# A change to a kernel

A Trainium2 kernel in raw Bass. Each change is traced through the code before it is run; then its result is given, and at the end why.

## The inputs

From the reference program:

~~~python
D_MODEL = 1024
BATCH = 1
SEQ = 512
DEPTH = 1
DEC_BATCH = 8
DEC_SEQ = 8
PAST_LEN = 2048
PAGE_SIZE = 128
N_HEADS = 8
HEAD_DIM = 128
HD_ATT = N_HEADS * HEAD_DIM
ATT_SCALE = HEAD_DIM ** -0.5
N_IDX_HEADS = 8
IDX_DIM = 64
IDX_SCALE = IDX_DIM ** -0.5 * N_IDX_HEADS ** -0.5
TOPK_MAX = 256
Q_BLOCK = 32
N_BUCKETS = 32
MAX_DISTANCE = 128
CHUNK = 128
SG_GROUPS = 8
SG_GROUP_DIM = 128
D_SG = SG_GROUPS * SG_GROUP_DIM
D_FF = 2816
CONV_W = 3
EPS = 1e-6
IN_SPLIT_SIZES = (HD_ATT, HD_ATT, HD_ATT, N_IDX_HEADS * IDX_DIM, N_IDX_HEADS, IDX_DIM, D_SG, D_SG, D_MODEL, D_MODEL)
W_IN_COLS = sum(IN_SPLIT_SIZES)
kernel_name = 'hybrid_dsa_gmlp_convffn_step'
_drawn_inputs = setup_inputs
def setup_inputs(seed: int = 0) -> dict:
    key = jax.random.key(seed)
    ks = jax.random.split(key, 24)
    f32 = jnp.float32
    n_pages = PAST_LEN // PAGE_SIZE
    n_used = DEC_BATCH * n_pages
    n_phys = n_used + n_used // 4
    def nrm(k, shape, scale=1.0):
        return jax.random.normal(k, shape, f32) * scale
    page_table = jax.random.permutation(ks[6], n_phys)[:n_used].reshape(DEC_BATCH, n_pages).astype(jnp.int32)
    return {
        'x_prompt': nrm(ks[0], (BATCH, SEQ, D_MODEL)),
        'x_sample': nrm(ks[1], (DEC_BATCH, DEC_SEQ, D_MODEL)),
        'cache_k': nrm(ks[2], (DEPTH, n_phys, PAGE_SIZE, N_HEADS, HEAD_DIM)),
        'cache_v': nrm(ks[3], (DEPTH, n_phys, PAGE_SIZE, N_HEADS, HEAD_DIM)),
        'cache_idx_k': nrm(ks[4], (DEPTH, n_phys, PAGE_SIZE, IDX_DIM)),
        'state_ffn_conv': nrm(ks[5], (DEPTH, DEC_BATCH, CONV_W - 1, 2 * D_FF)),
        'page_table': page_table,
        'rel_bias': nrm(ks[7], (N_BUCKETS, N_HEADS), 0.5),
        'norm_mix_g': 1.0 + nrm(ks[8], (DEPTH, D_MODEL), 0.05),
        'w_in': nrm(ks[9], (DEPTH, D_MODEL, W_IN_COLS), D_MODEL ** -0.5),
        'sg_norm_g': 1.0 + nrm(ks[10], (DEPTH, D_SG), 0.05),
        'sg_w_s': nrm(ks[11], (DEPTH, SG_GROUPS, CHUNK, CHUNK), CHUNK ** -0.5),
        'sg_b': 1.0 + nrm(ks[12], (DEPTH, SG_GROUPS, CHUNK), 0.05),
        'w_branch_a': nrm(ks[13], (DEPTH, HD_ATT, D_MODEL), HD_ATT ** -0.5),
        'w_branch_b': nrm(ks[14], (DEPTH, D_SG, D_MODEL), D_SG ** -0.5),
        'w_out': nrm(ks[15], (DEPTH, D_MODEL, D_MODEL), D_MODEL ** -0.5),
        'norm_ffn_g': 1.0 + nrm(ks[16], (DEPTH, D_MODEL), 0.05),
        'w_up': nrm(ks[17], (DEPTH, D_MODEL, 2 * D_FF), D_MODEL ** -0.5),
        'ffn_conv_w': nrm(ks[18], (DEPTH, CONV_W, 2 * D_FF), CONV_W ** -0.5),
        'ffn_conv_b': nrm(ks[19], (DEPTH, 2 * D_FF), 0.01),
        'w_down': nrm(ks[20], (DEPTH, D_FF, D_MODEL), D_FF ** -0.5),
        'norm_final_g': 1.0 + nrm(ks[21], (D_MODEL,), 0.05),
    }
def setup_inputs(seed=0):
    import zlib
    import numpy as np
    out = dict(_drawn_inputs(seed))
    spreads = {}
    factors = {'sg_b': 3.138, 'ffn_conv_b': 8.0}
    for name, (base, spread) in spreads.items():
        noise = np.random.default_rng([zlib.crc32(name.encode()), seed]).standard_normal(out[name].shape)
        drawn = base * np.exp(spread * noise) if base else spread * noise
        out[name] = jnp.asarray(drawn.astype(out[name].dtype))
    for name, factor in factors.items():
        out[name] = (out[name] * factor).astype(out[name].dtype)
    return out
~~~

## The kernel

This version passes the check below. Parts that the changes do not touch are left out, as marked.

~~~python
import math
from contextlib import ExitStack
import numpy as np
import concourse.bass as bass
from concourse import mybir
F32 = mybir.dt.float32
F32R = mybir.dt.float32r
I32 = mybir.dt.int32
ALU = mybir.AluOpType
ACT = mybir.ActivationFunctionType
AX_X = mybir.AxisListType.X
P = 128
D = 1024
KT = D // P
TP = 512
NB_, NS = 8, 8
TS = NB_ * NS
T = TP + TS
HALF = T // 2
R = 5
H, HD = 8, 128
IDX = 64
PAGE, NPAGES = 128, 16
PAST = PAGE * NPAGES
NKEY = PAST + NS
NPG = NPAGES + 1
NCOL = NPG * PAGE
HKEY = PAST // 2 + NS
FF = 2816
FB = FF // P
TOPK_P, TOPK_S = 128, 256
EPS = 1e-6
ATT_SCALE = HD ** -0.5
IDX_SCALE = IDX ** -0.5 * 8 ** -0.5
NEG = -float(2 ** 120)
MARK = -3.4028234663852886e38
ARENA = 16512
BIASW = 384
COL = dict(q=0, k=1024, v=2048, iq=3072, iw=3584, ik=3592, su=3656, sv=4680, ga=5704, gb=6728)
SP_OFF = [0, 128, 384, 768]
SP_COLS = 1280
_CONST = [('ident', 128), ('newcausal', 8), ('newblock', 64), ('caus', 128), ('bd', 64), ('rep', 64),
          ('swap', 128), ('dup', 128), ('selp', 512), ('selT', 256), ('hmask', 8), ('bucket', BIASW), ('lane', 8)]
KEPT = 6
# ... lines 45 to 48 left out
NCONST = _at
NKEPT = sum(w for _, w in _CONST[:KEPT])
def shape_constants():
    c = np.zeros((P, NCONST), np.float32)
    def put(name, a):
        o, w = COFF[name]
        a = np.asarray(a, np.float32).reshape(a.shape[0], -1)
        c[:a.shape[0], o:o + w] = a
# ... lines 57 to 74 left out
    put('newcausal', np.where(t[None, :] <= np.tile(t, 2 * NB_)[:, None], 0.0, NEG))
    b = np.repeat(np.arange(NB_), NS)
    put('newblock', np.tile(np.where(b[:, None] == b[None, :], 0.0, NEG), (2, 1)))
# ... lines 78 to 80 left out
    put('rep', (t[:, None] == np.tile(t, NB_)[None, :]).astype(np.float32))
# ... lines 82 to 87 left out
    put('lane', np.tile(2 * (i % 32)[:, None], (1, 8)))
    return c
def hybrid_kernel(nc, x_prompt, x_sample, cache_k, cache_v, cache_idx_k, state_ffn_conv, page_table, rel_bias,
# ... lines 91 to 95 left out
    bias_scr = nc.dram_tensor("bias_scratch", (P, H, BIASW), F32, kind="Internal").ap()
    mask_scr = nc.dram_tensor("mask_scratch", (TS, NCOL), F32, kind="Internal").ap()
    sv_scr = nc.dram_tensor("sv_scratch", (R, P, D), F32, kind="Internal").ap()
    side_scr = {k: nc.dram_tensor(f"{k}_scratch", (P, KT, T), F32, kind="Internal").ap() for k in ('ga', 'gb', 'su')}
    x_scr = [nc.dram_tensor(f"x_scratch{i}", (P, KT, T), F32, kind="Internal").ap() for i in range(2)]
    class Singles:
        def __init__(self, banks):
            self.banks, self.fills, self.slots = banks, 0, {}
        def add(self, *name):
            self.slots[name] = (self.fills, self.fills % self.banks, self.fills // self.banks)
            self.fills += 1
    class Pairs:
        def __init__(self):
            self.uses, self.at, self.slots = [0, 0], 0, {}
        def add(self, *name, at=None):
            at = self.at if at is None else at
            self.slots[name] = (at, self.uses[at])
            self.uses[at] += 1
            self.at = 1 - at
    single, pair = Singles(4), Pairs()
    def rows(*cs):
        return [('sv', c, r) for c in cs for r in range(R)]
    side = ([('ga', c) for c in range(8)] + [('gb', c) for c in range(4)] + rows(0, 1)
            + [('gb', c) for c in range(4, 8)] + [('su', c) for c in range(6)] + rows(2, 3)
            + [('su', c) for c in range(6, 8)])
    side_at, todo = {}, list(side)
    def steps(tile):
        return KT if tile[0] == 'sv' else 2 * KT
# ... lines 124 to 128 left out
    def quota(place):
        if place[0] == 'V':
            return 2 if place[3] % (4 if place[1] == 0 else 2) == 1 else 1
        if place[0] == 'K':
            return 4 + place[3]
        return {'start': 32, 'softmax': 16, 'end': 16}[place[0]]
# ... lines 135 to 173 left out
    single.add('s1n')
    pair.add('ssn', at=0)
    for c in range(8):
        pair.add('k', c)
    for r in range(R):
        for q in range(2):
            single.add('kt', r, q)
    for c in range(4):
        for r in range(R):
            pair.add('v', c, r)
    for r in range(4):
        single.add('pl', 0, r)
    for h in range(H + 1):
        if h < H:
            if h + 1 < H:
                for r in range(4):
                    single.add('pl', h + 1, r)
        if h:
            single.add('pv', h - 1)
        if h < H:
            for r in range(4):
                single.add('pt', h, r)
    for place in places:
        for tile, first, _ in part_at[place]:
            if first == 0:
                pair.add(*tile)
    for G in range(2):
        single.add('kl', G, NPAGES)
# ... lines 202 to 210 left out
    for c in range(8):
        pair.add('wa', c)
    single.add('w', 0)
    single.add('w', 1)
# ... lines 215 to 237 left out
    NW, NH = 3, 2
    chunks, slot_value, chunk_list = {}, [0] * NW, []
    def add_chunk(name, loads, last_tile):
        n = len(chunk_list)
        slot_value[n % NW] += 16 * loads
        chunks[name] = (n, slot_value[n % NW])
        chunk_list.append((name, last_tile))
# ... lines 245 to 263 left out
    DOWN = [(0, 0), (1, 0), (0, 1), (1, 1)] + [(c, kh) for c in range(2, 8) for kh in range(2)]
# ... lines 265 to 267 left out
    with ctx:
        def at(name, off, words, dt=F32, rows=P):
            return nc.alloc_sbuf_tensor_at(name, [rows, words], dt, offset=ARENA + 4 * off)
        def blocks(a, n):
            return a.rearrange("p (n c) -> p n c", n=n)
        BLK = KT * T
# ... lines 274 to 288 left out
        ST = at("ST", o_st, 120)
        VT = at("VT", o_vt, 200)
        ones = at("ones", o_ones, P)
        PTAB = at("PTAB", o_ptab, NB_ * NPAGES, I32, 1)
        CST = at("CST", o_cst, NCONST)
        NBr = blocks(at("NBr", o_nbr, 272)[:, :], 2)
        W = [at(f"W{i}", o_w + 2048 * i, 2048) for i in range(NW)]
        WL = [at(f"WL{i}", o_w + 2048 * i, 2048, F32R) for i in range(NW)]
        WH = [at(f"WH{i}", o_wh + 2048 * i, 2048, F32R) for i in range(NH)]
        R1 = at("R1", o_r1, 9728)
        R2 = at("R2", o_r2, 4608)
        SR = at("SR", o_sr, NCOL)
        R3 = at("R3", o_r3, 7424)
        RB = at("RB", o_rb, 2048)
        IKWT = blocks(at("IKWT", o_ikw, 360)[:, :], 5)
        IWS = blocks(at("IWS", o_ikw + 360, 40)[:, :], 5)
        KROW = at("KROW", o_ikw + 400, 32, I32)
        PROW = at("PROW", o_rb, 32, I32)
        class Act:
            def __init__(self, name, hi, lo, n=KT):
                self.whole = blocks(at(name, lo, n * T)[:, :], n)
                self.hi = blocks(at(name + "_hi", hi, n * T, F32R)[:, :], n)
                self.lo = blocks(at(name + "_lo", lo, n * T, F32R)[:, :], n)
            def hi_block(self, k):
                return self.hi[:, k, :]
            def lo_block(self, k):
                return self.lo[:, k, :]
            def whole_block(self, k):
                return self.whole[:, k, :]
# ... lines 318 to 322 left out
        GAT = blocks(at("GAT", o_xl, BLK)[:, :], KT)
        GBT = blocks(at("GBT", o_xh, BLK)[:, :], KT)
# ... lines 325 to 327 left out
        SQ = [blocks(at(f"SQ{i}", o, BLK)[:, :], KT) for i, o in enumerate((o_xh, o_r1, o_x))]
        YN = SQ[2]
        xT = [xT0, xT1, xT2]
        oaT, obT, mT = oa.whole, ob.whole, mg.whole
        NG = 18
        GA = [[at(f"G{i}{s}", o, 2 * T * n, d) for i, (o, n) in enumerate(((o_r1, NG), (o_xh, FB - NG)))]
              for s, d in (("", F32), ("_hilo", F32R))]
        o_conv = o_r1 + 2 * T * NG
        CV = at("CV", o_conv, 4752)
        RSF = at("RSF", o_conv + 4752, T)
        STH = at("STH", o_tmp, 1496)
        STG = at("STG", o_tmp, 2 * T)
        KNEW = blocks(STG[:, 128:640], H)
        stage = [STG[:, T * i:T * i + T] for i in range(2)]
        def gated(f, part):
            g, i = (0, f) if f < NG else (1, f - NG)
            return GA[1][g][:, 2 * T * i + T * part:2 * T * i + T * part + T]
        def gated_whole(f):
            g, i = (0, f) if f < NG else (1, f - NG)
            return GA[0][g][:, 2 * T * i + T:2 * T * i + 2 * T]
        def const(name, rows=P):
            o, w = COFF[name]
            return CST[0:rows, o:o + w]
        ident = const('ident')
        XL = blocks(R1[:, 0:5120], 5)
        BV = blocks(R1[:, 5120:8192], H)
        RBB = blocks(R1[0:32, 8192:9216], H)
        VR = blocks(R1[:, 9216:9472], 2)
        RBT = R1[0:32, 9472:9480]
        iqT = blocks(R2[:, 0:2304], 4)
        IKW = R2[:, 2304:2880]
        IKPAD = blocks(R2[:, 2880:3904], 2)
        MS = R3[:, 0:SP_COLS]
        IQB = blocks(R3[:, 1280:1792], 4)
        IQSW = blocks(R3[:, 1792:2048], 4)
        IKN = [R3[:, 2048 + 512 * i:2560 + 512 * i].rearrange("p (j a d) -> p j a d", j=4, a=2) for i in range(4)]
        IKT = [R3[:, 4096 + 512 * i:4608 + 512 * i] for i in range(2)]
        RL = [R3[:, 5120 + 512 * i:5632 + 512 * i] for i in range(2)]
        RL2 = [R3[:, 6144 + 512 * i:6656 + 512 * i] for i in range(2)]
        SWM = blocks(R3[:, 7168:7424], 4)
        IKNEW = blocks(ST[:, 0:32], 4)
        RLN = ST[:, 32:64]
        TMP32 = blocks(ST[:, 64:96], 4)
        IWC = ST[:, 96:100]
        MAX8P = ST[:, 100:108]
        M8 = ST[TS:P, 16:24]
        EDGE, ABOVE, EQUAL, ALLOWED, SECOND = (ST[:, i:i + 1] for i in range(5))
        RS = [SR[:, 0:T], RSF[:, :], RSF[:, :]]
        S, S1 = SR[:, 0:HKEY], SR[:, NCOL - HKEY:NCOL]
        MASK = SR[:, 0:NCOL - 1024]
        BEST, OTHER = STG[:, 640:896], STG[:, 896:1152]
        BT = blocks(RB[:, 0:2048], H)
        qT = blocks(R2[:, :], H)
        V = blocks(R1[:, 0:4096], 4)
        kT = blocks(R1[:, 4096:8704], H)
        Vn = R1[:, 8704:9728]
        MB = R3[:, 1280:2560]
        L = [R3[:, 2560 + 1280 * i:3840 + 1280 * i] for i in range(2)]
        PT = blocks(R3[:, 5120:7168], 4)
        KO = [R3[:, 5120 + 1024 * i:6144 + 1024 * i] for i in range(2)]
        ring = [R1[:, 1024 * i:1024 * i + 1024] for i in range(8)]
        LS = blocks(R2[:, 0:2 * NCOL], 2)
        OS = [blocks(R2[:, 256 * i:256 * i + 256], 2) for i in range(2)]
        MG = SR
        QN = blocks(R1[:, 8192:8704], H)
        NBd = [R2[:, 4352:4608], at("NBd1", o_ikw, 256)[:, :]]
        PTs = R3[:, 0:2 * NCOL].rearrange("p (g k c) -> p g k c", g=2, k=NPG)
        QB = R3[:, 4352:6400].rearrange("p (g h j c) -> p g h j c", g=2, h=H, j=4)
        kTn = blocks(R3[:, 6400:7424], H)
        KH = [R1[:, 2048 * i:2048 * i + 2048] for i in range(4)]
        KTB = [blocks(a, 2) for a in (RB[:, 0:2048], R3[:, 0:2048], R3[:, 2048:4096])]
        SV = blocks(R1[:, 4608:9728], 5)
        SG = R3[:, 0:1024]
        SB = blocks(R3[:, 1024:2048], 8)
        WS = blocks(R3[:, 2048:3072], 8)
        WT = blocks(R3[:, 3072:4096], 8)
        BD = blocks(R3[0:TS, 4096:4608], 8)
        TMPS = [SR[:, 576 * i:576 * i + 576] for i in range(2)]
        JUNK = SR[:, 1152:2176]
        HPb = [[CV[:, 594 * (2 * i + k):594 * (2 * i + k) + 594] for k in range(2)] for i in range(2)]
        CB = [[CV[:, 2376 + 592 * (2 * i + k):2968 + 592 * (2 * i + k)] for k in range(2)] for i in range(2)]
        SRAW = blocks(R1[:, 5760:6528], 6)
        STT_ = STH[:, 0:704]
        HCP = STH[:, 704:792]
        HCS = STH[:, 792:1496]
        CO = blocks(RB[:, 0:896], 7)
        YO = blocks(R1[:, 0:1024 * R], R)
        MX = [ST[:, 24 + 16 * i:28 + 16 * i] for i in range(2)]
        NM = [ST[:, 28 + 16 * i:32 + 16 * i] for i in range(2)]
        SU = [ST[:, 32 + 16 * i:36 + 16 * i] for i in range(2)]
        RC = [ST[:, 36 + 16 * i:40 + 16 * i] for i in range(2)]
        SS = ST[:, 60:65]
        PEAKS = blocks(ST[:, 112:118], 2)
        PS = ctx.enter_context(nc.psum_tensor("PS", [P, 8, 512], F32))
        sems = {}
        def S_(name):
            if name not in sems:
                sems[name] = ctx.enter_context(nc.semaphore(name))
            return sems[name]
# ... lines 427 to 435 left out
        def bank(*n):
            return PS[:, 4 + single.slots[n][1], :]
        def pbank(*n):
            return PS[:, 2 * pair.slots[n][0]:2 * pair.slots[n][0] + 2, :]
        def ptile(*n):
            return pbank(*n)[:, :, 0:HALF]
        def halves(a):
            return a.rearrange("p (a t) -> p a t", a=2)
        def filled(e, *n):
            if n in single.slots:
                e.wait_ge(single_filled, single.slots[n][0] + 1)
            else:
                at, use = pair.slots[n]
                e.wait_ge(pair_filled[at], use + 1)
        def drained(e, *n):
            if n in single.slots:
                e.wait_ge(single_drained[single.slots[n][1]], single.slots[n][2] + 1)
            else:
                at, use = pair.slots[n]
                e.wait_ge(pair_drained[at], use + 1)
        def claim(e, *n):
            if n in single.slots:
                _, k, use = single.slots[n]
                if use:
                    e.wait_ge(single_drained[k], use)
            else:
                k, use = pair.slots[n]
                if use:
                    e.wait_ge(pair_drained[k], use)
        def drains(*n):
            return single_drained[single.slots[n][1]] if n in single.slots else pair_drained[pair.slots[n][0]]
        def width(r):
            return P if r < 4 else TS
        def chunk_used(e, n):
            name, last_tile = chunk_list[n]
            if name[0] == 'dn' and name[2] == 0:
                e.wait_ge(S_("down_halves"), name[1] + 1)
            else:
                filled(e, *last_tile)
        def key_freed(e, G, n):
            if n >= 4:
                e.wait_ge(S_("k_transposed"), 32 * G + n - 3)
            elif G:
                e.wait_ge(S_("v_pages_used"), 64 * G - 6 + 2 * n)
            elif n == 2:
                filled(e, 'pv', H - 1)
                e.wait_ge(S_("v_stored"), 32)
        def page_freed(e, G, n):
            if n < 8:
                e.wait_ge(S_("k_transposed"), 32 * G + 29 + n // 2)
            else:
                e.wait_ge(S_("v_pages_used"), 64 * G + n - 7)
        def next_chunk(tile):
            n = chunk_of(tile)
            return chunk_list[n + NW][0] if chunk_list[n][1] == tile else None
        def chunk_of(tile):
            return chunks[(tile[0], tile[1])][0] if tile[0] == 'sv' else chunks[(tile[0], tile[1] // 2)][0]
        def chunk_words(name):
            return {'ikw': 72 * KT, 'dn': 11 * P}.get(name[0], 256 * KT)
        POOL_SPLITS = ('k', 'v')
# ... lines 496 to 500 left out
        def split_low(e, *name):
            n, c = chunks[name][0], chunk_words(name)
            e.wait_ge(S_("high_ready"), n + 1)
            e.tensor_tensor(WL[n % NW][:, 0:c], W[n % NW][:, 0:c], WH[n % NH][:, 0:c].bitcast(F32),
                            ALU.subtract).then_inc(low_count[name][0], 1)
        def down_splits(c):
            return (4 + c,) if c < 2 else (2 * c + 2, 2 * c + 3) if c < 7 else ()
# ... lines 508 to 522 left out
            def after(*tile):
                for n in first.get(tile, ()):
                    if n + 1 < len(chunk_list):
                        split(*chunk_list[n + 1][0])
            return after
        def page_id(e, b, kp):
            return e.value_load(PTAB[0:1, b * NPAGES + kp:b * NPAGES + kp + 1], min_val=0, max_val=n_phys - 1)
        def idx_pages(e, s, a):
            kc, p = s // 4, s % 4
            for j in range(4):
                v = page_id(e, 2 * p + a, 4 * kc + j)
                e.dma_start(IKN[s % 4][:, j, a, :], cache_idx_k[0, bass.ds(v, 1), :, :].rearrange("o p d -> (o p) d"))\
                    .then_inc(idx_in[a][s % 4], 16)
        def load_page(e, G, n):
            page_freed(e, G, n)
            v = page_id(e, 4 * G + n // 16, n % 16)
            e.dma_start(ring[(n + 4) % 8], cache_v[0, bass.ds(v, 1)].rearrange("o p h d -> (o p) (h d)"))\
                .then_inc(page_in[n % 8], 16)
        def load_keys(e, G, n):
            key_freed(e, G, n)
            kp, a = n // 2, n % 2
            e.indirect_dma_start(out=KH[(n + 2) % 4], out_offset=None,
                                 in_=cache_k[0].rearrange("n (k r) h d -> (n k) (r h d)", r=2),
                                 in_offset=bass.IndirectOffsetOnAxis(ap=KROW[:, 16 * G + kp:16 * G + kp + 1], axis=0),
                                 element_offset=2 * D * a).then_inc(key_in[n % 4], 16)
# ... lines 548 to 611 left out
            def side_loads(*place):
                for tile in side_at.get(place, ()):
                    name = next_chunk(tile)
                    if name:
                        load_chunk(name)
# ... lines 617 to 692 left out
        def _(pool):
            steps = [0]
            def link(ins):
                steps[0] += 1
                ins.then_inc(S_("pool_step"), 1)
                pool.wait_ge(S_("pool_step"), steps[0])
# ... lines 699 to 754 left out
            def bias_mask(h):
                for r in range(4):
                    if h:
                        drained(pool, 'pl', h - 1, r)
                    o = SP_OFF[r] + P * (r - 1)
                    if r > 1:
                        pool.tensor_scalar(MB[:, SP_OFF[r]:o], MS[:, SP_OFF[r]:o], BT[:, h, 0:1], None, ALU.add)
                    if r == 0:
                        last = pool.tensor_tensor(MB[:, 0:128], MS[:, 0:128], BT[:, h, 128:256], ALU.add)
                    else:
                        last = pool.tensor_tensor(MB[:, o:o + 256], MS[:, o:o + 256], BT[:, h, :], ALU.add)
                    last.then_inc(S_("bias_mask_ready"), 1)
# ... lines 767 to 777 left out
            pool.wait_ge(S_("k_stored1"), 32)
            filled(pool, 'pl', H - 1, 3)
            link(pool.tensor_copy(KNEW, kT[:, :, TP:T]))
            link(pool.tensor_copy(QN, qT[:, :, TP:T]))
            load_keys(pool, 0, 0)
            load_keys(pool, 0, 1)
            filled(pool, 'pv', H - 1)
            drained(pool, 'pv', H - 1)
            pool.memset(QB, 0.0).then_inc(S_("queries_cleared"), 1)
            load_keys(pool, 0, 2)
            load_keys(pool, 0, 3)
# ... lines 789 to 820 left out
            def squares_sum(i):
                for k in range(1, 7):
                    pool.wait_ge(S_("squares_act"), (0, 4, 12)[i] + k + 1)
                    pool.tensor_tensor(SQ[i][:, 0, :], SQ[i][:, 0, :], SQ[i][:, k, :], ALU.add)\
                        .then_inc(S_("squares_summed"), 1)
                    pool.wait_ge(S_("squares_summed"), 6 * i - 6 + k)
# ... lines 827 to 854 left out
        def _(pe):
            def done(ins, *n):
                ins.then_inc(single_filled if n in single.slots else pair_filled[pair.slots[n][0]], 1)
            def split(name, width, nk=KT):
                n = chunks[name][0]
                pe.wait_ge(*low_count[name])
                return (blocks(WH[n % NH][:, 0:nk * width], nk), blocks(WL[n % NW][:, 0:nk * width], nk))
            def products(out, wts, cols, x, k, n, tokens, first, last):
                hi, lo = wts
                pe.matmul(out, hi[:, k, cols], x.hi_block(n)[:, tokens], start=first, stop=False)
                pe.matmul(out, hi[:, k, cols], x.lo_block(n)[:, tokens], start=False, stop=False)
                return pe.matmul(out, lo[:, k, cols], x.hi_block(n)[:, tokens], start=False, stop=last)
            def project3(name, wts, cols, x, ready=None):
                claim(pe, *name)
                m = cols.stop - cols.start
                for a in range(2):
                    for k in range(KT):
                        if ready and a == 0:
                            ready(k)
                        last = products(ptile(*name)[0:m, a, :], wts, cols, x, k, k,
                                        slice(HALF * a, HALF * a + HALF), k == 0, k == KT - 1)
                done(last, *name)
            def column(c):
                return slice(P * (c % 2), P * (c % 2) + P)
            def rms_sum(i, k):
# ... lines 880 to 885 left out
                for a in range(2):
# ... lines 887 to 890 left out
                    if k == KT - 1:
                        done(last, 'rms', i, a)
            def row_tile(kind, c, r, first=0, last=KT):
                hi, lo = split((kind, c), 256)
                if first == 0:
                    claim(pe, kind, c, r)
                out, t = pbank(kind, c, r)[0:width(r), 0, 0:256], slice(P * r, P * r + width(r))
                for k in range(first, last):
                    pe.matmul(out, xn1.hi_block(k)[:, t], hi[:, k, :], start=(k == 0), stop=False)
                    pe.matmul(out, xn1.hi_block(k)[:, t], lo[:, k, :], start=False, stop=False)
                    end = pe.matmul(out, xn1.lo_block(k)[:, t], hi[:, k, :], start=False, stop=(k == KT - 1))
                if last == KT:
                    done(end, kind, c, r)
            def column_tile(kind, c, first=0, last=2 * KT):
                wts = split((kind, c // 2), 256)
                if first == 0:
                    claim(pe, kind, c)
                for n in range(first, last):
                    a, k = n // KT, n % KT
                    end = products(ptile(kind, c)[:, a, :], wts, column(c), xn1, k, k,
                                   slice(HALF * a, HALF * a + HALF), k == 0, k == KT - 1)
                if last == 2 * KT:
                    done(end, kind, c)
            def side_parts(*place):
                for tile, first, last in part_at[place]:
                    (row_tile if tile[0] == 'sv' else column_tile)(*tile, first, last)
            pe.wait_ge(S_("ident_in"), 16)
            for r in range(R):
                pe.wait_ge(S_(f"x_in{r}"), 16)
# ... lines 920 to 1021 left out
            def prompt_logits(h):
                for r in range(4):
                    claim(pe, 'pl', h, r)
                    done(pe.matmul(bank('pl', h, r)[:, 0:P * (r + 1)], qT[:, h, P * r:P * r + P],
                                   kT[:, h, 0:P * (r + 1)], start=True, stop=True), 'pl', h, r)
            for c in range(4):
                if c == 3:
                    prompt_logits(0)
                for r in range(R):
                    row_tile('v', c, r)
            drained(pe, 'v', 3, 4)
            for h in range(H + 1):
                if h < H:
                    if h + 1 < H:
                        prompt_logits(h + 1)
                if h:
                    drained(pe, 'pt', h - 1, 3)
                    claim(pe, 'pv', h - 1)
                    for s in range(4):
                        last = pe.matmul(bank('pv', h - 1)[:, P * s:TP], V[:, s, HD * (h - 1):HD * h],
                                         PT[:, s, P * s:TP], start=(s == 0), stop=(s == 3), skip_group_check=True)
                    done(last, 'pv', h - 1)
                if h < H:
                    for r in range(4):
                        pe.wait_ge(S_("probs_ready"), 4 * h + r + 1)
                        claim(pe, 'pt', h, r)
                        for s in range(r + 1):
                            last = pe.transpose(bank('pt', h, r)[:, P * s:P * s + P],
                                                L[h % 2][:, SP_OFF[r] + P * s:SP_OFF[r] + P * s + P], ident)
                        done(last, 'pt', h, r)
            side_parts('start')
            for G in range(2):
                if G == 0:
# ... lines 1055 to 1204 left out
        def _(act):
            def split_high(*name):
                n, value = chunks[name]
                act.wait_ge(weights_in[n % NW], value)
                if n >= NH:
                    chunk_used(act, n - NH)
                c = chunk_words(name)
                act.activation(WH[n % NH][:, 0:c], W[n % NW][:, 0:c], ACT.Copy).then_inc(S_("high_ready"), 1)
            def square(i, kind, c):
                if kind:
                    drained(act, kind, c)
                act.activation(SQ[i][:, c, :], xT[i][:, c, :], ACT.Square).then_inc(S_("squares_act"), 1)
            def root(i):
                drained(act, 'rms', i, 0)
                drained(act, 'rms', i, 1)
                act.activation(RS[i], RS[i], ACT.Sqrt).then_inc(S_("rms_root"), 1)
            def high(x, k, ready, value, signal):
                act.wait_ge(S_(ready), value)
                act.activation(x.hi_block(k), x.whole_block(k), ACT.Copy).then_inc(S_(signal), 1)
            after = split_after(split_high)
            def side_tile(*tile):
# ... lines 1226 to 1241 left out
            def sides(*place):
                for tile in side_at.get(place, ()):
                    side_tile(*tile)
            def query(c):
                after('q', c)
                filled(act, 'q', c)
                act.activation(halves(qT[:, c, :]), ptile('q', c), ACT.Copy, scale=ATT_SCALE).then_inc(drains('q', c), 1)
            for r in range(R):
                filled(act, 'x', r, 0)
                act.activation(xT0[:, 0:4, P * r:P * r + width(r)], blocks(bank('x', r, 0), 4)[:, :, 0:width(r)],
                               ACT.Copy).then_inc(drains('x', r, 0), 1)
            drained(act, 'x', R - 1, 0)
            for k in range(4):
# ... lines 1255 to 1257 left out
            for h in range(H):
                filled(act, 'bias', h)
                act.activation(BV[:, h, :], bank('bias', h)[:, 0:BIASW], ACT.Copy).then_inc(drains('bias', h), 1)
            for k in range(KT):
                high(xn1, k, "xn_whole", k + 1, "xn_high")
            for m in range(4):
                after('iq', m)
                filled(act, 'iq', m)
                act.activation(halves(iqT[:, m, :]), ptile('iq', m), ACT.Copy).then_inc(drains('iq', m), 1)
            after('ikw')
            filled(act, 'ikw')
            act.activation(halves(IKW[0:72, :]), ptile('ikw')[0:72], ACT.Copy).then_inc(drains('ikw'), 1)
            k = 0
            for r in range(1, 4):
# ... lines 1272 to 1278 left out
            for s in range(18):
                if s < 16:
                    filled(act, 't', s)
                    if s >= 2:
                        filled(act, 's1', s - 2)
                    act.activation(IKT[s % 2], bank('t', s), ACT.Copy).then_inc(drains('t', s), 1)
                if 1 <= s < 17:
                    filled(act, 's1', s - 1)
# ... lines 1287 to 1292 left out
                    act.activation(RL2[(s - 1) % 2], bank('s1', s - 1), ACT.Relu).then_inc(drains('s1', s - 1), 1)
                if s % 2 == 1 and s < 16:
                    query(s // 2)
            filled(act, 's1n')
            act.activation(RLN, bank('s1n')[:, 0:32], ACT.Relu).then_inc(drains('s1n'), 1)
            act.wait_ge(S_("bias_out"), 16)
            for c in range(8):
                after('k', c)
                filled(act, 'k', c)
                act.activation(halves(kT[:, c, :]), ptile('k', c), ACT.Copy).then_inc(drains('k', c), 1)
            for r in range(R):
                for q in range(2):
                    filled(act, 'kt', r, q)
                    if r >= 2 and q == 0:
                        act.wait_ge(S_(f"k_stored{r % 2}"), 16 * (r // 2))
                    act.activation(KO[r % 2][0:width(r), 512 * q:512 * q + 512], bank('kt', r, q)[0:width(r)],
                                   ACT.Copy).then_inc(drains('kt', r, q), 1)
            def prompt_exp(h):
                act.wait_ge(S_("max_ready"), h + 1)
                for r in range(4):
                    n, o = P * (r + 1), SP_OFF[r]
                    last = act.activation(L[h % 2][:, o:o + n], L[h % 2][:, o:o + n], ACT.Exp,
                                          bias=NM[h % 2][:, r:r + 1], accum_out=SU[h % 2][:, r:r + 1])
                last.then_inc(S_("exp_done"), 1)
            for c in range(4):
# ... lines 1318 to 1322 left out
                if c == 3:
                    after('v', 3, 0)
                    prompt_exp(0)
                for r in range(R):
                    if c < 3:
                        after('v', c, r)
                    filled(act, 'v', c, r)
                    dst = V[:, r, 256 * c:256 * c + 256] if r < 4 else Vn[0:TS, 256 * c:256 * c + 256]
                    act.activation(dst, pbank('v', c, r)[0:width(r), 0, 0:256], ACT.Copy).then_inc(drains('v', c, r), 1)
            for h in range(H + 1):
                if h:
                    filled(act, 'pv', h - 1)
                    if h == 1:
                        act.wait_ge(S_("x_out"), 16)
                    act.activation(oaT[:, h - 1, 0:TP], bank('pv', h - 1), ACT.Copy).then_inc(drains('pv', h - 1), 1)
                if h < H:
                    if h == 0:
                        act.wait_ge(S_("k_stored0"), 48)
                        act.wait_ge(S_("k_stored1"), 32)
                    for r in range(4):
                        filled(act, 'pt', h, r)
                        act.activation(PT[:, 0:r + 1, P * r:P * r + P], blocks(bank('pt', h, r), 4)[:, 0:r + 1, :],
                                       ACT.Copy).then_inc(drains('pt', h, r), 1)
                    if h + 1 < H:
                        prompt_exp(h + 1)
            act.wait_ge(S_("queries_cleared"), 1)
            for G in range(2):
                for bb in range(4):
                    for j in range(4):
                        t = TP + 32 * G + 8 * bb
                        last = act.activation(QB[32 * bb:32 * bb + 32, G, :, j, 8 * bb:8 * bb + 8],
                                              qT[32 * j:32 * j + 32, :, t:t + 8], ACT.Copy)
            last.then_inc(S_("sample_queries"), 1)
            act.wait_ge(S_("sample_mask"), 1)
            act.dma_start(mask_scr[:, 0:1024], MASK[0:TS, 0:1024]).then_inc(S_("mask_out"), 16)
            act.dma_start(mask_scr[:, 1024:NCOL], MASK[TS:P, :]).then_inc(S_("mask_out"), 16)
# ... lines 1359 to 1387 left out
            for g in range(8):
                act.activation(oa.hi_block(g), oa.whole_block(g), ACT.Copy).then_inc(S_("oa_high"), 1)
            sides('end')
            after('wa', 0)
# ... lines 1392 to 1412 left out
            def gated_high(f):
                act.wait_ge(S_("act_whole"), f + 1)
                act.activation(gated(f, 0), gated_whole(f), ACT.Copy).then_inc(S_("act_high"), 1)
            for f in range(FB):
                for k in range(2):
# ... lines 1418 to 1451 left out
        def _(dve):
            steps = [0]
            def link(ins):
                steps[0] += 1
                ins.then_inc(S_("dve_step"), 1)
                dve.wait_ge(S_("dve_step"), steps[0])
            def low(x, k, ready, value, signal):
                dve.wait_ge(S_(ready), value)
                dve.tensor_tensor(x.lo_block(k), x.whole_block(k), x.hi_block(k).bitcast(F32), ALU.subtract)\
                    .then_inc(S_(signal), 1)
            after = split_after(lambda *name: split_low(dve, *name) if name[0] not in POOL_SPLITS else None)
            def squares_low():
                for k in range(4, 8):
                    dve.tensor_tensor(SQ[0][:, k, :], xT0[:, k, :], xT0[:, k, :], ALU.mult)\
                        .then_inc(S_("squares_dve"), 1)
# ... lines 1467 to 1473 left out
                def whole(k):
                    dst = YN if i == 2 else (xn1, xn2)[i].whole
                    dve.scalar_tensor_tensor(dst[:, k, :], xT[i][:, k, :], VT[:, gcol + k:gcol + k + 1], RS[i],
                                             ALU.mult, ALU.mult).then_inc(S_("xn_whole"), 1)
# ... lines 1478 to 1525 left out
            def prompt_best(r):
                n, o = P * (r + 1), SP_OFF[r]
                for k in range(TOPK_P // 8):
                    link(dve.max(MAX8P, MS[:, o:o + n]))
                    link(dve.match_replace(MS[:, o:o + n], MAX8P, MS[:, o:o + n], MARK))
                dve.tensor_scalar(MS[:, o:o + n], MS[:, o:o + n], MARK, NEG, ALU.not_equal, ALU.mult)\
                    .then_inc(S_("prompt_mask"), 1)
# ... lines 1533 to 1565 left out
            for i in range(TOPK_S // 8):
# ... lines 1567 to 1570 left out
                else:
                    dve.max(eight, rest).then_inc(S_("best_lists"), 1)
            def sample_mask():
                both = STG[:, 640:1152]
                dve.wait_ge(S_("other_lists"), 32)
                link(dve.tensor_tensor(S1[:, 0:TOPK_S], BEST, backwards(OTHER), ALU.max))
                link(dve.tensor_reduce(EDGE, S1[:, 0:TOPK_S], AX_X, ALU.min))
                link(dve.tensor_scalar(S1[:, 0:2 * TOPK_S], both, EDGE, 0.0, ALU.is_gt, ALU.add, accum_out=ABOVE))
                link(dve.tensor_scalar(S1[:, 0:TOPK_S], OTHER, EDGE, 0.0, ALU.is_equal, ALU.add, accum_out=EQUAL))
                link(dve.scalar_tensor_tensor(ALLOWED, EQUAL, SECOND, ABOVE, ALU.mult, ALU.add))
                link(dve.tensor_scalar(ALLOWED, ALLOWED, -1.0, float(TOPK_S), ALU.mult, ALU.add))
                link(dve.tensor_scalar(S1, S, EDGE, None, ALU.is_equal))
                link(dve.tensor_tensor_scan(S1, S1, S, 0.0, ALU.add, ALU.bypass))
                link(dve.tensor_scalar(S1, S1, ALLOWED, None, ALU.is_le))
                link(dve.scalar_tensor_tensor(S1, S, EDGE, S1, ALU.is_equal, ALU.mult))
                link(dve.scalar_tensor_tensor(S1, S, EDGE, S1, ALU.is_gt, ALU.add))
                link(dve.tensor_scalar(M8, S1[TS:P, 1024:HKEY], 0.0, NEG, ALU.is_equal, ALU.mult))
                link(dve.tensor_scalar(MASK[:, 0:1024], S1[:, 0:1024], 0.0, NEG, ALU.is_equal, ALU.mult))
                dve.memset(MASK[TS:P, 1024 + TS:], NEG)
                dve.tensor_tensor(MASK[TS:P, 1024:1024 + TS].rearrange("p (b t) -> p b t", b=8),
                                  const('newblock')[TS:P, :].rearrange("p (b t) -> p b t", b=8),
                                  M8[:, None, :].broadcast_to([TS, 8, 8]), ALU.add).then_inc(S_("sample_mask"), 1)
            def prompt_max(h):
                for r in range(4):
                    n, o = P * (r + 1), SP_OFF[r]
                    dve.wait_ge(S_("bias_mask_ready"), 4 * h + r + 1)
                    filled(dve, 'pl', h, r)
                    dve.tensor_tensor_reduce(out=L[h % 2][:, o:o + n], in0=bank('pl', h, r)[:, 0:n], in1=MB[:, o:o + n],
                                             scale=1.0, scalar=MARK, op0=ALU.add, op1=ALU.max,
                                             accum_out=MX[h % 2][:, r:r + 1]).then_inc(drains('pl', h, r), 1)
                drained(dve, 'pl', h, 3)
                dve.tensor_scalar(NM[h % 2], MX[h % 2], -1.0, None, ALU.mult).then_inc(S_("max_ready"), 1)
            prompt_max(0)
            sample_mask()
            for h in range(H):
                dve.wait_ge(S_("exp_done"), h + 1)
                link(dve.reciprocal(RC[h % 2], SU[h % 2]))
# ... lines 1608 to 1615 left out
            def splits(*place):
                for tile in side_at.get(place, ()):
                    after(*tile)
            splits('start')
            for G in range(2):
                def logits(kp):
                    filled(dve, 'kl', G, kp)
                    for g in range(2):
                        out, mask = LS[:, g, P * kp:P * kp + P], MG[:, P * kp:P * kp + P]
                        here = bank('kl', G, kp)[:, P * g:P * g + P]
                        if kp >= NPAGES - 1:
                            mask = out
                        if kp < NPAGES:
                            out, here, mask = by_rest(out), blocks(here, 4), by_rest(mask)
                        last = dve.scalar_tensor_tensor(out, here, NBr[:, g, 0:1], mask, ALU.add, ALU.add)
                    last.then_inc(drains('kl', G, kp), 1)
                def transposed(kp):
                    for a in range(2):
                        n = 2 * kp + a
                        dve.wait_ge(key_in[n % 4], 16 * (8 * G + n // 4 + 1))
                        if n in (1, 2):
                            if G == 0:
                                filled(dve, 'pv', H - 1)
                            else:
                                filled(dve, 'o', 0, 3)
                        if n >= 3:
                            if n % 2 == 0:
                                filled(dve, 'kl', G, (n - 3) // 2)
                            else:
                                dve.wait_ge(S_("k_half_used"), 16 * G + (n - 3) // 2 + 1)
                        elif G and n == 0:
                            filled(dve, 'kl', 0, NPAGES - 1)
                        dve.transpose(KTB[n % 3], blocks(KH[(n + 2) % 4], 2))\
# ... lines 1649 to 1670 left out
                link(dve.tensor_reduce(MX[0][:, 0:2], PEAKS, AX_X, ALU.max))
                dve.tensor_scalar(NM[0][:, 0:2], MX[0][:, 0:2], -1.0, None, ALU.mult).then_inc(S_("sample_max"), 1)
                splits('softmax', G)
                dve.wait_ge(S_("sample_exp"), 2 * G + 2)
# ... lines 1675 to 1752 left out
            def residual(kind, x, back, c):
                filled(dve, kind, c)
                dve.wait_ge(S_(back), 16)
                dve.tensor_tensor(halves(x[:, c, :]), halves(x[:, c, :]), ptile(kind, c), ALU.add)\
                    .then_inc(drains(kind, c), 1)
# ... lines 1758 to 1767 left out
            def gated_low(f):
                dve.wait_ge(S_("act_high"), f + 1)
                dve.tensor_tensor(gated(f, 1), gated_whole(f), gated(f, 0).bitcast(F32), ALU.subtract)\
                    .then_inc(S_("act_ready"), 1)
            for f in range(FB):
# ... lines 1773 to 1785 left out
                dve.tensor_tensor(a[:, 0:TP], cg[:, 0:TP], cv[:, 0:TP], ALU.mult)
                dve.tensor_tensor(blocks(a[:, TP:T], 8), window(cg), window(cv), ALU.mult).then_inc(S_("act_whole"), 1)
                if f:
                    gated_low(f - 1)
# ... lines 1790 to 1811 left out
def backwards(a):
    n = a.shape[-1]
    return bass.AP(a.tensor, a.offset + n - 1, [a.ap[0], [-1, n]])
def by_rest(a):
    return a.rearrange("p (k r) -> p r k", r=4)
def window(c):
    return bass.AP(c.tensor, c.offset + 514, [c.ap[0], [10, 8], [1, 8]])
_INS = ['x_prompt', 'x_sample', 'cache_k', 'cache_v', 'cache_idx_k', 'state_ffn_conv', 'page_table', 'rel_bias',
        'norm_mix_g', 'w_in', 'sg_norm_g', 'sg_w_s', 'sg_b', 'w_branch_a', 'w_branch_b', 'w_out', 'norm_ffn_g',
        'w_up', 'ffn_conv_w', 'ffn_conv_b', 'w_down', 'norm_final_g']
_OUTS = [(1, TP, D), (NB_, NS, D), (1, 1, TP, H, HD), (1, 1, TP, H, HD), (1, 1, TP, IDX), (1, 1, 2, 2 * FF),
         (1, NB_, NS, H, HD), (1, NB_, NS, H, HD), (1, NB_, NS, IDX), (1, NB_, 2, 2 * FF), (1, NB_, NS, D)]
def kernel(**inputs):
# ... lines 1825 to 1828 left out
    for name in _INS:
        a = np.ascontiguousarray(inputs[name])
        arrays[f"in_{name}"] = a
        args.append(nc.dram_tensor(f"in_{name}", a.shape, mybir.dt.from_np(a.dtype), kind="ExternalInput").ap())
    c = shape_constants()
    arrays["in_consts"] = c
    args.append(nc.dram_tensor("in_consts", c.shape, F32, kind="ExternalInput").ap())
    for i, shape in enumerate(_OUTS):
        args.append(nc.dram_tensor(f"out_{i}", shape, F32, kind="ExternalOutput").ap())
# ... lines 1838 to 1841 left out
~~~

## The check

Each version is built for the chip and then run in the instruction-level simulator with its race detector on. The run must end, and the outputs must be finite and agree with the reference within bounds. A version can fail by a data race, a semaphore race, a deadlock, NaN or inf, wrong values, a read of memory that it has not written, or a refusal by the build. The simulator fills memory that was never written with NaN and refuses most reads of bytes that still belong to an earlier tile.

## Change 1, to the kernel above

~~~diff
--- before.py
+++ after.py
@@ -188,11 +188,6 @@
             if h + 1 < H:
                 for r in range(4):
                     single.add('pl', h + 1, r)
-        if h:
-            single.add('pv', h - 1)
-        if h < H:
-            for r in range(4):
-                single.add('pt', h, r)
     for place in places:
         for tile, first, _ in part_at[place]:
             if first == 0:
@@ -439,6 +434,8 @@
             return PS[:, 2 * pair.slots[n][0]:2 * pair.slots[n][0] + 2, :]
         def ptile(*n):
             return pbank(*n)[:, :, 0:HALF]
+        TURNED = [PS[:, 0, 0:128], PS[:, 0, 128:384], PS[:, 1, 0:384], PS[:, 2, :]]
+        HEAD_OUT = PS[:, 3, :]
         def halves(a):
             return a.rearrange("p (a t) -> p a t", a=2)
         def filled(e, *n):
@@ -478,7 +475,7 @@
             elif G:
                 e.wait_ge(S_("v_pages_used"), 64 * G - 6 + 2 * n)
             elif n == 2:
-                filled(e, 'pv', H - 1)
+                e.wait_ge(S_("head_made"), H)
                 e.wait_ge(S_("v_stored"), 32)
         def page_freed(e, G, n):
             if n < 8:
@@ -781,8 +778,8 @@
             link(pool.tensor_copy(QN, qT[:, :, TP:T]))
             load_keys(pool, 0, 0)
             load_keys(pool, 0, 1)
-            filled(pool, 'pv', H - 1)
-            drained(pool, 'pv', H - 1)
+            pool.wait_ge(S_("head_made"), H)
+            pool.wait_ge(S_("head_out"), H)
             pool.memset(QB, 0.0).then_inc(S_("queries_cleared"), 1)
             load_keys(pool, 0, 2)
             load_keys(pool, 0, 3)
@@ -901,6 +898,7 @@
                     end = pe.matmul(out, xn1.lo_block(k)[:, t], hi[:, k, :], start=False, stop=(k == KT - 1))
                 if last == KT:
                     done(end, kind, c, r)
+            side_first = {pair.slots[tile][0]: tile for tile in side[1::-1]}
             def column_tile(kind, c, first=0, last=2 * KT):
                 wts = split((kind, c // 2), 256)
                 if first == 0:
@@ -913,6 +911,8 @@
                     done(end, kind, c)
             def side_parts(*place):
                 for tile, first, last in part_at[place]:
+                    if tile == side_first[1] and first == 0:
+                        pe.wait_ge(S_("head_out"), H)
                     (row_tile if tile[0] == 'sv' else column_tile)(*tile, first, last)
             pe.wait_ge(S_("ident_in"), 16)
             for r in range(R):
@@ -1030,25 +1030,27 @@
                 for r in range(R):
                     row_tile('v', c, r)
             drained(pe, 'v', 3, 4)
+            drained(pe, 'v', 3, 3)
             for h in range(H + 1):
                 if h < H:
                     if h + 1 < H:
                         prompt_logits(h + 1)
                 if h:
-                    drained(pe, 'pt', h - 1, 3)
-                    claim(pe, 'pv', h - 1)
+                    pe.wait_ge(S_("turned_out"), 4 * h)
+                    if h > 1:
+                        pe.wait_ge(S_("head_out"), h - 1)
                     for s in range(4):
-                        last = pe.matmul(bank('pv', h - 1)[:, P * s:TP], V[:, s, HD * (h - 1):HD * h],
+                        last = pe.matmul(HEAD_OUT[:, P * s:TP], V[:, s, HD * (h - 1):HD * h],
                                          PT[:, s, P * s:TP], start=(s == 0), stop=(s == 3), skip_group_check=True)
-                    done(last, 'pv', h - 1)
+                    last.then_inc(S_("head_made"), 1)
                 if h < H:
                     for r in range(4):
                         pe.wait_ge(S_("probs_ready"), 4 * h + r + 1)
-                        claim(pe, 'pt', h, r)
                         for s in range(r + 1):
-                            last = pe.transpose(bank('pt', h, r)[:, P * s:P * s + P],
+                            last = pe.transpose(TURNED[r][:, P * s:P * s + P],
                                                 L[h % 2][:, SP_OFF[r] + P * s:SP_OFF[r] + P * s + P], ident)
-                        done(last, 'pt', h, r)
+                        if r:
+                            last.then_inc(S_("turned"), 1)
             side_parts('start')
             for G in range(2):
                 if G == 0:
@@ -1308,9 +1310,9 @@
                     act.activation(KO[r % 2][0:width(r), 512 * q:512 * q + 512], bank('kt', r, q)[0:width(r)],
                                    ACT.Copy).then_inc(drains('kt', r, q), 1)
             def prompt_exp(h):
-                act.wait_ge(S_("max_ready"), h + 1)
                 for r in range(4):
                     n, o = P * (r + 1), SP_OFF[r]
+                    act.wait_ge(S_("max_ready"), 4 * h + r + 1)
                     last = act.activation(L[h % 2][:, o:o + n], L[h % 2][:, o:o + n], ACT.Exp,
                                           bias=NM[h % 2][:, r:r + 1], accum_out=SU[h % 2][:, r:r + 1])
                 last.then_inc(S_("exp_done"), 1)
@@ -1331,20 +1333,20 @@
                     act.activation(dst, pbank('v', c, r)[0:width(r), 0, 0:256], ACT.Copy).then_inc(drains('v', c, r), 1)
             for h in range(H + 1):
                 if h:
-                    filled(act, 'pv', h - 1)
+                    act.wait_ge(S_("head_made"), h)
                     if h == 1:
                         act.wait_ge(S_("x_out"), 16)
-                    act.activation(oaT[:, h - 1, 0:TP], bank('pv', h - 1), ACT.Copy).then_inc(drains('pv', h - 1), 1)
+                    act.activation(oaT[:, h - 1, 0:TP], HEAD_OUT, ACT.Copy).then_inc(S_("head_out"), 1)
                 if h < H:
                     if h == 0:
                         act.wait_ge(S_("k_stored0"), 48)
                         act.wait_ge(S_("k_stored1"), 32)
                     for r in range(4):
-                        filled(act, 'pt', h, r)
-                        act.activation(PT[:, 0:r + 1, P * r:P * r + P], blocks(bank('pt', h, r), 4)[:, 0:r + 1, :],
-                                       ACT.Copy).then_inc(drains('pt', h, r), 1)
-                    if h + 1 < H:
-                        prompt_exp(h + 1)
+                        act.wait_ge(S_("turned"), 3 * h + max(r, 1))
+                        act.activation(PT[:, 0:r + 1, P * r:P * r + P], blocks(TURNED[r], r + 1),
+                                       ACT.Copy).then_inc(S_("turned_out"), 1)
+                if h + 1 < H:
+                    prompt_exp(h + 1)
             act.wait_ge(S_("queries_cleared"), 1)
             for G in range(2):
                 for bb in range(4):
@@ -1590,6 +1592,10 @@
                 dve.tensor_tensor(MASK[TS:P, 1024:1024 + TS].rearrange("p (b t) -> p b t", b=8),
                                   const('newblock')[TS:P, :].rearrange("p (b t) -> p b t", b=8),
                                   M8[:, None, :].broadcast_to([TS, 8, 8]), ALU.add).then_inc(S_("sample_mask"), 1)
+            def negated(h, r):
+                drained(dve, 'pl', h, r)
+                dve.tensor_scalar(NM[h % 2][:, r:r + 1], MX[h % 2][:, r:r + 1], -1.0, None, ALU.mult)\
+                    .then_inc(S_("max_ready"), 1)
             def prompt_max(h):
                 for r in range(4):
                     n, o = P * (r + 1), SP_OFF[r]
@@ -1598,10 +1604,11 @@
                     dve.tensor_tensor_reduce(out=L[h % 2][:, o:o + n], in0=bank('pl', h, r)[:, 0:n], in1=MB[:, o:o + n],
                                              scale=1.0, scalar=MARK, op0=ALU.add, op1=ALU.max,
                                              accum_out=MX[h % 2][:, r:r + 1]).then_inc(drains('pl', h, r), 1)
-                drained(dve, 'pl', h, 3)
-                dve.tensor_scalar(NM[h % 2], MX[h % 2], -1.0, None, ALU.mult).then_inc(S_("max_ready"), 1)
+                    if r:
+                        negated(h, r - 1)
+                negated(h, 3)
+            sample_mask()
             prompt_max(0)
-            sample_mask()
             for h in range(H):
                 dve.wait_ge(S_("exp_done"), h + 1)
                 link(dve.reciprocal(RC[h % 2], SU[h % 2]))
@@ -1635,7 +1642,7 @@
                         dve.wait_ge(key_in[n % 4], 16 * (8 * G + n // 4 + 1))
                         if n in (1, 2):
                             if G == 0:
-                                filled(dve, 'pv', H - 1)
+                                dve.wait_ge(S_("head_made"), H)
                             else:
                                 filled(dve, 'o', 0, 3)
                         if n >= 3:
~~~

### Trace

1. Hunks, in order.
- Slot list: 'pv' and 'pt' leave the single-bank rotation (banks 4 to 7); 'pl' stays.
- `TURNED[0..3]` are PSUM bank 0 columns 0:128, bank 0 columns 128:384, bank 1 columns 0:384 and bank 2 whole. `HEAD_OUT` is bank 3. Banks 0,1 are pair 0 and banks 2,3 are pair 1.
- `key_freed` waits on `head_made >= 8`.
- Pool waits on `head_made` and `head_out >= 8` before the `QB` memset.
- `side_first` maps pair index to one of the first two side tiles.
- `side_parts`: the first side tile on pair 1 waits on `head_out >= 8`.
- PE prompt loop: adds `drained 'v',3,3`, uses `turned_out`, `head_out`, `head_made` and `turned`, and drops `claim` for 'pt' and 'pv'.
- `prompt_exp` waits on `max_ready` per row block.
- ACT loop reads `HEAD_OUT` and `TURNED[r]`.
- DVE: `negated(h, r)` per row block; `sample_mask()` moves ahead of `prompt_max(0)`.
- `transposed` waits on `head_made >= 8`.

2. First use of banks 0 to 3. The 'v' tiles alternate pairs, so ('v',3,3) and ('v',3,4) are the last use of each pair. PE waits for both to be drained before the loop, which orders the first transposes after ACT's last 'v' reads. Shapes agree: `TURNED[r]` is 128(r+1) wide and `blocks(TURNED[r], r + 1)` matches `PT[:, 0:r + 1, P * r:P * r + P]`. Head 0 writes every column that ACT then reads.

3. Bank 0 holds two tiles. The Trainium skill, "PSUM — Partial Sum Buffer", states that two engines on one bank and quadrant collide even at different columns. Can ACT read `TURNED[0]` while PE writes `TURNED[1]`? `turned` rises only for r = 1, 2, 3, three per head. ACT waits for `3 * h + max(r, 1)`: h=0 gives 1, 1, 2, 3; h=3 gives 10, 10, 11, 12; h=7 gives 22, 22, 23, 24. The r=0 read waits for the end of r=1, after which PE writes banks 1 and 2 only. Matmuls complete in program order by that page, so the last transpose's increment covers the earlier ones.

4. Rewrite of `TURNED` by the next head. With `claim` gone, the guard is `pe.wait_ge(S_("turned_out"), 4 * h)` under `if h:`, placed before the transposes of head h. At h=1 it needs 4, all copies of head 0; at h=7 it needs 28; at h=8 it needs 32, the total. The same wait orders the PE read of `PT` after ACT wrote it.

5. `PT` rewrite and `HEAD_OUT`. ACT at trip h waits `head_made >= h` before the copy out and before overwriting `PT`, so the matmuls reading the old `PT` are complete. PE at trip h waits `head_out >= h - 1` before rewriting bank 3: trip 2 needs 1, trip 8 needs 7. The group uses `start=(s == 0)` over all 512 columns of a bank that no other group shares. `head_made` and `head_out` each end at 8, matching the waits on Pool, DVE and `key_freed`.

6. Side tiles on pair 1. `side[1::-1]` is ('ga',1), ('ga',0), one per pair if these are the first two `pair.add` calls; `part_at` is built in lines left out. The first tile on pair 1 writes banks 2 and 3 and now waits `head_out >= 8`. The first tile on pair 0 writes banks 0 and 1, whose last reads are covered by `turned_out >= 32` at trip 8.

7. The 'pl' rotation. Previously each head added 4 'pl', 1 'pv' and 4 'pt' fills, so ('pl',h,r) and ('pl',h+1,r) sat on different banks with different drain counters. Now the 'pl' fills are consecutive: with f the fill number of ('pl',0,0), ('pl',h,r) is f+4h+r, bank (f+r)%4 for every h, and use u_r+h. `claim(pe,'pl',h+1,r)` waits until DVE drained ('pl',h,r), so the bank data are ordered.

8. A new way to meet an old wait. Pool's `bias_mask(h)` runs `drained(pool, 'pl', h - 1, r)`, which is `single_drained[k] >= u_r + h`. That counter next rises when DVE drains ('pl',h,r). DVE does so only after `bias_mask_ready >= 4h+r+1`, which Pool raises after that wait. The next increment therefore follows the wait. For DVE's own `drained(dve,'pl',h,r)` in `negated`, the next increment is its own later instruction.

9. `single_filled` is one counter raised by PE alone, with threshold waits. `filled(pool,'pl',H-1,3)` uses the recomputed slot. After the loop, ('kl',0,16) claims bank f%4 with the use following ('pl',7,0), which DVE drains.

10. `max_ready`. `negated` runs four times per head: r−1 for r = 1, 2, 3, then 3. Counts for head h are 4h+1 to 4h+4, and ACT waits for exactly these: 1..4 at h=0, 29..32 at h=7. Each `negated` first waits on the drain semaphore of the instruction that wrote `MX[:, r]`, which closes the same-engine read-after-write that the Trainium skill, "VectorE: DVE Perf Modes", warns of. ACT's Exp on block r of `L` follows that chain. DVE meanwhile writes block r+1 of `L` and column r+1 of `NM`, which are disjoint bytes. Overwriting `NM[h%2]` for head h+2 follows `exp_done >= h+1` in DVE's loop; the call of `prompt_max(h+1)` is in lines left out.

11. `sample_mask()` first. It uses `ST[:, 0:5]`, `M8` at `ST` 16:24, `S1`, `MASK` and `STG`; `prompt_max` uses `ST` 24:32, `L` and `MB`. There is no overlap. Can `other_lists >= 32` depend on `prompt_max(0)`? Its producer is left out. Previously DVE blocked on it right after `prompt_max(0)` and before `exp_done`. A cycle needs the producer to sit behind a drain of ('pl',0,r), for example behind `bias_mask(1)` on Pool or `prompt_exp(0)` on ACT. A value of 32 suggests two DMAs; which queue issues them is not printed, so this stays open.

12. Deadlock in the loop. PE: logits(0), v(3,·), `drained v,3,4`. ACT: `prompt_exp(0)` first, then the v copies. Exp needs `max_ready`, which needs only logits(0) and the bias mask, both earlier. With two pairs PE stalls on v(3,2) until ACT proceeds, with no cycle. Trip 0: PE logits(1) claims drains of head 0, already done, then waits `probs_ready`. ACT copies head 0, then `prompt_exp(1)`. Trip 1: logits(2) needs `prompt_max(1)`, which needs logits(1) and `bias_mask(1)`, both earlier. If DVE issued `prompt_max(h+1)` before the probabilities of head h, logits(h+1) is still issued ahead of those transposes. `L[h%2]` rewritten by `prompt_max(h+2)` against the transposes of head h is guarded by the fill of ('pl',h+2,r), issued at trip h+1 after those transposes.

13. Removed waits. Dropping the 'pt' and 'pv' claims removes PE waits on DVE drains of 'pl' banks and ACT drains of earlier tiles; steps 2 to 5 list their replacements. Lines left out may still name 'pt' or 'pv' slots; they are not guessed at. Five new semaphores are small against the 256 on the core, of which some are reserved.

14. Weighing. No printed access lacks an order. The riskiest new access is ACT's read of `TURNED[0]` in the bank shared with `TURNED[1]`, closed by `act.wait_ge(S_("turned"), 3 * h + max(r, 1))`, with `turned_out >= 4 * h` closing the rewrite. The remaining doubt is the unseen producer of `other_lists` and the unseen DVE loop body. The version should pass.

Verdict before the run: it passes the check (chance of passing: 72 in 100).

### Result

The version passed the check.

## Why change 1 passed

A near version failed with a data race:

~~~text
PsumBankConflict: PSUM bank conflict (core 0): Activation READ(PS) and the earlier PE WRITE(PS) both use PSUM bank 0, partitions 0-31, and nothing orders them: the earlier instruction is PE instruction #1748 and engine Activation is only synchronized with PE instructions through #1746.
Prior Instruction I-6920 :  PE Matmult out=[dt.float32@PS_set+256:[[4096, 128], [1, 128]]] in=[dt.float32@CST_53_set:[[1880, 128], [1, 128]], dt.float32@R3_66_set+2816:[[7424, 128], [1, 128]]] start_tensor_calc=True stop_tensor_calc=True is_transpose=True tile_size=(128, 128) tile_position=(0, 0)  update:S[turned]++1
[cut]
~~~

From that version to this one:

~~~diff
--- before.py
+++ after.py
@@ -1050,5 +1050,6 @@
                             last = pe.transpose(TURNED[r][:, P * s:P * s + P],
                                                 L[h % 2][:, SP_OFF[r] + P * s:SP_OFF[r] + P * s + P], ident)
-                        last.then_inc(S_("turned"), 1)
+                        if r:
+                            last.then_inc(S_("turned"), 1)
             side_parts('start')
             for G in range(2):
@@ -1342,5 +1343,5 @@
                         act.wait_ge(S_("k_stored1"), 32)
                     for r in range(4):
-                        act.wait_ge(S_("turned"), 4 * h + r + 1)
+                        act.wait_ge(S_("turned"), 3 * h + max(r, 1))
                         act.activation(PT[:, 0:r + 1, P * r:P * r + P], blocks(TURNED[r], r + 1),
                                        ACT.Copy).then_inc(S_("turned_out"), 1)
~~~

The weak spot is PSUM bank 0, shared by `TURNED[0]` (columns 0:128) and `TURNED[1]` (128:384). The rule comes from the Trainium skill, "PSUM — Partial Sum Buffer": two engines on one bank and quadrant collide even at different columns, so the guard must go by bank.

In the near version every r raised `turned`, and ACT waited for `4 * h + r + 1`. Its copy of `TURNED[0]` was released after the single r=0 transpose, while PE went on with the two r=1 transposes in the same bank. The message fits. The write lands at `PS_set+256`, which is 128 + 128, so r=1, s=1. Its input `R3_66_set+2816` is 2560 + 128 + 128, inside `L[0]`. ACT is ordered only through #1746, two before #1748, which fits the r=0 transpose. The r=1 copy waits for the `turned` increment that #1748 itself carries, so the unordered read of bank 0 is the r=0 copy.

Here `if r:` drops the r=0 increment, and `act.wait_ge(S_("turned"), 3 * h + max(r, 1))` holds the r=0 copy until the last r=1 transpose completes. `pe.wait_ge(S_("turned_out"), 4 * h)` keeps the next head out of the bank. The earlier kernel gave each 'pt' tile a whole bank under `claim`. On the chip: not run.

The trace in hindsight. Step 3 decided it; its counts hold.

- Step 3, "banks 1 and 2 only": the next trip's `prompt_logits` also writes banks 4 to 7 before the `turned_out` wait; harmless.
- Step 7, "sat on different banks": heads 0, 1 and 2 started at fills f, f+4 and f+12, the same banks; the shift begins at head 3, f+21.
- Step 10, "DVE meanwhile writes block r+1 of `L`": `negated(h, r)` is issued after the reduce of block r+1, so the later writes go to blocks r+2 onward; the bytes are still disjoint.
- Step 12, "needs only logits(0) and the bias mask": `sample_mask()` now runs ahead of `prompt_max(0)` on DVE, so the first `max_ready` also needs `other_lists >= 32`.
- Step 13, "Five new semaphores": four, `head_made`, `head_out`, `turned`, `turned_out`.

Steps 6, 10, 11, 12 and 13 leaned on left-out lines; step 11 guessed two DMAs. The passed check settles the `other_lists` cycle, the pairing in `side_first` and leftover 'pt' or 'pv' names.

To carry over. When several matmul or transpose outputs are packed into one PSUM bank and quadrant, check that the reader of the first waits for the last PE write to that bank, not only for its own columns, or that PE waits for that reader before it writes the bank again. Recount the semaphore thresholds for the first, a middle and the last trip.
